# A change to a kernel

A Trainium2 kernel in raw Bass for eight cores. Each change is traced through the code before it is run; then its result is given, and at the end why.

## The inputs

From the reference program:

~~~python
D_MODEL = 1024
BATCH = 1
SEQ = 1024
DEPTH = 1
CHUNK = 64
Q_BLOCK = 128
HEAD_DIM = 64
N_SB_HEADS = 8
N_FOX_HEADS = 8
SB_WIDTH = N_SB_HEADS * HEAD_DIM
FOX_WIDTH = N_FOX_HEADS * HEAD_DIM
N_BRANCHES = 2
D_FF = 2816
CONV_WIDTH = 3
EPS = 1e-6
OFF_SB = 0
OFF_FOX = OFF_SB + 3 * SB_WIDTH
OFF_FORGET = OFF_FOX + 3 * FOX_WIDTH
OFF_GATE = OFF_FORGET + N_FOX_HEADS
IN_COLS = OFF_GATE + N_BRANCHES * D_MODEL
kernel_name = "hybrid_stickbreak_fox_convffn"
_drawn_inputs = setup_inputs
def setup_inputs(seed: int = 0) -> dict:
    key = jax.random.key(seed)
    ks = jax.random.split(key, 16)
    nrm = lambda k, shape, fan_in: jax.random.normal(k, shape, jnp.float32) * fan_in ** -0.5
    gain = lambda k, shape: 1.0 + 0.1 * jax.random.normal(k, shape, jnp.float32)
    return {
        "x": jax.random.normal(ks[0], (BATCH, SEQ, D_MODEL), jnp.float32),
        "g_mix": gain(ks[1], (DEPTH, D_MODEL)),
        "w_in": nrm(ks[2], (DEPTH, D_MODEL, IN_COLS), D_MODEL),
        "b_forget": jax.random.uniform(ks[3], (DEPTH, N_FOX_HEADS), jnp.float32, 1.0, 5.0),
        "b_gate": 0.01 * jax.random.normal(ks[4], (DEPTH, N_BRANCHES * D_MODEL), jnp.float32),
        "g_q": gain(ks[5], (DEPTH, HEAD_DIM)),
        "g_k": gain(ks[6], (DEPTH, HEAD_DIM)),
        "w_o_sb": nrm(ks[7], (DEPTH, SB_WIDTH, D_MODEL), SB_WIDTH),
        "w_o_fox": nrm(ks[8], (DEPTH, FOX_WIDTH, D_MODEL), FOX_WIDTH),
        "w_out": nrm(ks[9], (DEPTH, D_MODEL, D_MODEL), D_MODEL),
        "g_ffn": gain(ks[10], (DEPTH, D_MODEL)),
        "w_up": nrm(ks[11], (DEPTH, D_MODEL, 2 * D_FF), D_MODEL),
        "conv_w": nrm(ks[12], (DEPTH, CONV_WIDTH, 2 * D_FF), CONV_WIDTH),
        "conv_b": 0.01 * jax.random.normal(ks[13], (DEPTH, 2 * D_FF), jnp.float32),
        "w_down": nrm(ks[14], (DEPTH, D_FF, D_MODEL), D_FF),
    }
def setup_inputs(seed=0):
    import zlib
    import numpy as np
    out = dict(_drawn_inputs(seed))
    spreads = {}
    factors = {'b_gate': 25.936, 'g_q': 3.476, 'g_k': 3.37, 'conv_b': 8.0}
    for name, (base, spread) in spreads.items():
        noise = np.random.default_rng([zlib.crc32(name.encode()), seed]).standard_normal(out[name].shape)
        drawn = base * np.exp(spread * noise) if base else spread * noise
        out[name] = __import__('jax').numpy.asarray(drawn.astype(out[name].dtype))
    for name, factor in factors.items():
        out[name] = (out[name] * factor).astype(out[name].dtype)
    return out
~~~

## The kernel

This version passes the check below. Parts that the changes do not touch are left out, as marked.

~~~python
from contextlib import ExitStack
import concourse.bass as bass
from concourse import mybir
F32 = mybir.dt.float32
F32R = mybir.dt.float32r
ALU = mybir.AluOpType
ACT = mybir.ActivationFunctionType
NCORES = 8
P = 128
S = 1024
D = 1024
H = 8
# ... lines 13 to 16 left out
KT = D // P
TB = S // P
# ... lines 19 to 21 left out
T = P + HALO
OWN0 = S - T
PAIRS = H // 2
# ... lines 25 to 27 left out
SB, FX = 0, 1
# ... lines 29 to 38 left out
ORDER = [("v", SB, i) for i in range(4)]
ORDER += [("q", SB, p) for p in range(PAIRS - 1)]
for _p in range(PAIRS):
    ORDER += [("k", _p), ("q", FX, _p)] + [("q", SB, PAIRS - 1)] * (_p == 0)
ORDER += [("k", PAIRS)]
ORDER += [("v", FX, i) for i in range(4)]
for _p in range(3):
    ORDER += [("k", PAIRS + 1 + _p)] + [("gate", 3 * _p + j) for j in range(3)]
ORDER += [("gate", m) for m in range(9, 2 * KT)]
ORDER += [("branch", m) for m in range(KT)] + [("out", m) for m in range(KT)]
for _f in range(FT + DOWN_LAG):
    if _f < FT:
        ORDER += [("up", 0, _f), ("up", 1, _f)]
    if _f >= DOWN_LAG:
        ORDER += [("down", _f - DOWN_LAG)]
NW = len(ORDER)
WIDX = {key: w for w, key in enumerate(ORDER)}
Q_AT = {key[1:]: n for n, key in enumerate(key for key in ORDER if key[0] == "q")}
Q_GROUPS = [(SB, 0, PAIRS - 1), (SB, PAIRS - 1, PAIRS), (FX, 0, PAIRS)]
GATE_BANK = [0, 0, 1] * 3 + [m % 2 for m in range(2 * KT - 9)]
ITEMS = []
for _i in range(4):
    ITEMS += [("x", 2 * _i), ("w", _i), ("x", 2 * _i + 1)]
ITEMS += [("w", w) for w in range(4, NW)]
ITEM_OF_W = {n: i for i, (kind, n) in enumerate(ITEMS) if kind == "w"}
ITEM_OF_X = {n: i for i, (kind, n) in enumerate(ITEMS) if kind == "x"}
def whole(w):
    return ORDER[w][0] in ("q", "gate", "branch", "out", "up")
SPLIT = [w for w in range(NW) if not whole(w)]
FIRST_DOWN = SPLIT.index(WIDX["down", 0])
def slot_of(w):
    if whole(w):
        return None
    n = SPLIT.index(w)
    if n >= FIRST_DOWN:
        late = (n - FIRST_DOWN) % (KT + RING)
        return ("ring", (FIRST_DOWN + late - RING - 2) % RING) if late < RING else ("x", late - RING)
    if RING <= n < RING + 2:
        return ("keys", n - RING)
    return ("ring", n if n < RING else (n - RING - 2) % RING)
PREV = [max([u for u in range(w) if slot_of(u) and slot_of(u) == slot_of(w)], default=None) for w in range(NW)]
LATE_ITEM = [ITEM_OF_W[WIDX["out", RAWS]], ITEM_OF_W[WIDX["up", 0, 0]] + RAWS + 1]
LOAN_ITEM, LOAN_END = ITEM_OF_W[WIDX["v", FX, 0]], ITEM_OF_W[WIDX["gate", 14]]
RAW, _free = [], list(range(RAWS))
for _i in range(len(ITEMS)):
    if _i == LOAN_ITEM:
        LOAN = _free.pop(0)
    if _i == LOAN_END:
        _free.insert(0, LOAN)
    if _i in LATE_ITEM:
        _free.insert(0, RAWS + LATE_ITEM.index(_i))
    RAW.append(_free.pop(0))
    _free.append(RAW[-1])
RAW_PREV = [max([j for j in range(i) if RAW[j] == RAW[i]], default=None) for i in range(len(ITEMS))]
LOAN_PREV = max(j for j in range(LOAN_ITEM) if RAW[j] == LOAN)
RAW_FILLS = [sum(RAW[j] == RAW[i] for j in range(i + 1)) for i in range(len(ITEMS))]
def splitter(i):
# ... lines 96 to 102 stand in the diff
LOW_COUNT = [sum(splitter(j) == splitter(i) for j in range(i + 1)) for i in range(len(ITEMS))]
def unit_index(a):
    return a if a < SB_HALO else a - 1
def build(nc, xt, wall, cols_in, mats_in, hmask_in, pad_in, out):
    cum_dram = nc.dram_tensor("neg_cum_forget", (H, S), F32, kind="Internal").ap()
    with ExitStack() as ctx:
        def sb(name, shape, dt=F32):
            return ctx.enter_context(nc.sbuf_tensor(name, shape, dt))
        def ps(name):
            return ctx.enter_context(nc.psum_tensor(name, [P, 2 * HALF], F32))
        def sem(name):
            return ctx.enter_context(nc.semaphore(name))
        raw = [sb(f"raw{j}", [P, W])[:] for j in range(RAWS)]
        ring_h = [sb(f"ring_h{j}", [P, W], F32R) for j in range(RING)]
        ring_l = [sb(f"ring_l{j}", [P, W], F32R) for j in range(RING)]
        x_scaled = sb("own_x_scaled", [P, KT, T])
        xhl = sb("x_split", [P, KT, 2, S], F32R)
        v_t = sb("v_split", [P, TB * H * 2 * HD], F32R)
        v = v_t[:].rearrange("p (t h s d) -> p t h s d", t=TB, h=H, s=2)
        kk = sb("k_split", [P, 4, S], F32R)
        prob_t = sb("prob", [P, 3 * S])
        prob_buf = [prob_t[:, S * j:S * j + S] for j in range(3)]
        pt_t = sb("prob_turned", [P, 2 * KT * T], F32R)
        pt = pt_t[:, 0:4 * HALF].rearrange("p (f k s t) -> p f k s t", f=2, k=4, s=2)
        q_t = sb("q_split", [P, 2 * KT * T], F32R)
        qhl = q_t[:].rearrange("p (m e s t) -> p m e s t", m=PAIRS, e=2, s=2)
        wf = pt_t[:, 0:5 * KT * H].rearrange("p (k r h) -> p k r h", k=KT, r=5)
        pth = sb("halo_prob_turned", [P, TB, 2, HALO * H], F32R)
        rms_t = sb("token_scale", [P, KT * T])
        rms = rms_t[:, 0:S]
        stage_t = sb("stage", [P, KT * T])
        stage = [stage_t[:, HALF * c:HALF * c + HALF] for c in range(2)]
        o_t = sb("attn_out", [P, KT * T])
        o_full = o_t[:].rearrange("p (k t) -> p k t", k=KT)
        cum_t = sb("cum", [P, KT * T])
        cum = cum_t[:, 0:S]
        qf_t = sb("q_full", [P, PAIRS * T])
        qf = qf_t[:].rearrange("p (m t) -> p m t", m=PAIRS)
        norm = sb("norm", [P, PAIRS * T])
        otmp = sb("otmp", [P, 2 * P])
        otmp_h = sb("otmp_halo", [P, PAIRS, 2 * HALO])
        halo_q = sb("halo_queries", [P, 2, HALO_AT + P], F32R)
        rown = sb("own_scale", [P, T])
        cols = sb("cols", [P, NCOLS])
        mats = sb("mats", [P, 2, P])
# ... lines 148 to 156 left out
        gates_by = [t.rearrange("p (m b t) -> p m b t", m=n, b=2)[:, j] for t, n in (
            (prob_t[:, 3 * S - 6 * T:3 * S], 3), (qf_t[:], 2), (rms_t[:, 0:6 * T], 3)) for j in range(n)]
# ... lines 159 to 162 left out
        cum_halo = stage_t[0:2 * H, 0:S]
# ... lines 164 to 166 left out
        x_own = prob_t[:, 0:KT * T].rearrange("p (k t) -> p k t", k=KT)
# ... lines 168 to 180 left out
        halo_low = [prob_t[:, 2 * S:2 * S + HALF], norm[:, 0:HALF]]
        halo_z = [cum_t[0:2 * H, 0:S], sc[FX_HALO % 2][0:2 * H, :]]
        v_bank = [pjb[0], pjb[1], sc[0][:, 0:HALF], sc[0][:, HALF:], sc[1][:, 0:HALF], sc[1][:, HALF:], tp, pjb[0]]
        q_bank = {SB: [sc[1][:, 0:HALF], sc[1][:, HALF:], tp, pjb[1]], FX: [pjb[0]] * PAIRS}
# ... lines 185 to 195 left out
        own_scaled, q_scaled, q_high, q_low = (sem(n) for n in ("own_scaled", "q_scaled", "q_high", "q_low"))
# ... lines 197 to 208 left out
        hp_turned, hp_high, hp_low, hpv_done, hq_act, hq_dve, hq_picked, h_half, h_osum, h_odone = (sem(n) for n in (
            "hp_turned", "hp_high", "hp_low", "hpv_done", "hq_act", "hq_dve", "hq_picked", "h_half", "h_osum", "h_odone"))
        g_scaled, g_sig = sem("g_scaled"), sem("g_sig")
        y_mul, y_add = sem("y_mul"), sem("y_add")
        x_own_in, x2_done, x2_sq, ss_added, ss2, r2_ln, r2_done = (sem(n) for n in (
            "x_own_in", "x2_done", "x2_sq", "ss_added", "ss2", "r2_ln", "r2_done"))
# ... lines 215 to 218 left out
        def parts(w):
            kind, j = slot_of(w)
            if kind == "ring":
                return ring_h[j][:], ring_l[j][:]
            if kind == "keys":
# ... lines 224 to 227 left out
        def split_ready(eng, w):
            eng.wait_ge(*low_done(ITEM_OF_W[w]))
# ... lines 230 to 233 left out
        def norm_bank(p):
            return turn_bank[0] if p == PAIRS else pjb
        def heads_of(p):
            a = 2 * p if p < PAIRS else 2 * p + 1
            return a, a + 1
        def scores_of(a):
            return halo_z[(SB_HALO, FX_HALO).index(a)] if a in (SB_HALO, FX_HALO) else sc[a % 2][:]
        def halo_picked():
            return tp[:, 0:H * 33].rearrange("p (m e x) -> p m e x", e=2, x=33)[:, :, :, 0:32:8]
        def branch_of(a):
            return SB if a <= SB_HALO else FX
        def k_slot(a):
            u = unit_index(a)
            return 2 * (u // 2 % 2) + u % 2
        def k_split_at(a, c):
            u = unit_index(a)
            return 4 * (u // 2) + 2 * c + u % 2 + 1
        def rows_of(a):
            lo, hi = slice(0, HD), slice(HD, P)
            return (lo, hi) if unit_index(a) % 2 == 0 else (hi, lo)
        block = ctx.enter_context(nc.Block())
        @block.sync
        def _(sp):
            def load(i):
                j = RAW_PREV[i]
                if j is not None:
                    if splitter(j):
                        sp.wait_ge(*low_done(j))
                    else:
                        sp.wait_ge(w_used, ITEMS[j][1] + 1)
                    if ITEMS[j][0] == "x":
                        sp.wait_ge(squared, ITEMS[j][1] + 1)
                elif i >= RAWS:
                    sp.wait_ge(w_used, WIDX["out", 0] if RAW[i] == RAWS else WIDX["up", 0, 0])
                if i == LOAN_END:
                    sp.wait_ge(score_free, SB_HALO + H)
                kind, n = ITEMS[i]
                sp.dma_start(raw[RAW[i]], xt[n] if kind == "x" else wall[n]).then_inc(raw_in[RAW[i]], 16)
            sp.dma_start(cols[:], cols_in).then_inc(cols_sem, 16)
            for i in range(3):
                load(i)
            sp.dma_start(mats[:], mats_in[:, 0:2, :]).then_inc(mats_sem, 16)
            sp.dma_start(stage_t[:, 0:2 * P].rearrange("p (a b) -> p a b", a=2), mats_in[:, 2:4, :]).then_inc(masks_sem, 16)
            sp.dma_start(hmask[:], hmask_in).then_inc(masks_sem, 16)
            sp.dma_start(o_t[0:H, 0:S], pad_in).then_inc(pad_sem, 16)
            for i in range(3, len(ITEMS)):
# ... lines 280 to 288 stand in the diff
            sp.wait_ge(stored[1], 16)
        @block.gpsimd
        def _(pool):
            pool.memset(ones[:], 1.0).then_inc(ones_set, 1)
            pool.memset(halo_q[:].bitcast(F32), 0.0).then_inc(halo_q_set, 1)
            pool.wait_ge(mats_sem, 16)
            pool.tensor_copy(identr[:], ident).then_inc(const_r, 1)
            pool.wait_ge(masks_sem, 32)
            pool.tensor_copy(maskr[:], stage_t[:, 0:2 * P].rearrange("p (a b) -> p a b", a=2)).then_inc(const_r, 1)
            def halo_queries(p):
                pool.wait_ge(q_low, 3 if p >= PAIRS else 2 if p == PAIRS - 1 else 1)
                if p:
                    pool.wait_ge(halo_scored, p)
                else:
                    pool.wait_ge(halo_q_set, 1)
                for e in range(2):
                    at = halo_q[:, e, HALO_AT:HALO_AT + 64].rearrange("p (s k n) -> p s k n", s=2, n=8)[:, :, 0:HALO, 0]
                    o = pool.tensor_copy(at, qhl[:, p % PAIRS, e, :, 0:HALO].bitcast(F32))
                o.then_inc(halo_q_in, 1)
# ... lines 308 to 321 stand in the diff
                i = ITEM_OF_W[w]
                pe.wait_ge(raw_in[RAW[i]], 16 * RAW_FILLS[i])
                for kt in kts:
                    if ready:
                        ready(kt)
                    mm = pe.matmul(o[:, 0:T], raw[RAW[i]][:, kt * P:(kt + 1) * P], moving[:, kt, :], start=kt == first, stop=kt == last)
                return mm
            def v_step(o, t, kt, hi, lo, start, stop):
                xh, xl = (xhl[:, kt, s, t * P:(t + 1) * P] for s in range(2))
                pe.matmul(o, xh, hi, start=start, stop=False)
                pe.matmul(o, xh, lo, start=False, stop=False)
                return pe.matmul(o, xl, hi, start=False, stop=stop)
            def v_sb(t, kts):
                for kt in kts:
                    hi, lo = (a[:, HALF * (kt % 2):HALF * (kt % 2) + HALF] for a in parts(kt // 2))
                    mm = v_step(v_bank[t], t, kt, hi, lo, kt == 0, kt == KT - 1)
                    if t == TB - 1 and kt % 2 == 1:
                        mm.then_inc(w_used, 1)
                return mm
            def forget(o, c):
                for kt in range(KT):
                    for part in range(2):
                        mm = pe.matmul(o[0:5 * H, :], wf[:, kt, :, :], xhl[:, kt, part, HALF * c:HALF * c + HALF],
                                       start=kt == 0 and part == 0, stop=kt == KT - 1 and part == 1)
                mm.then_inc(forget_done, 1)
            def queries(br, p):
                w = WIDX["q", br, p]
                pe.wait_ge(own_scaled, KT)
                plain(q_bank[br][p], w, range(KT), x_scaled).then_inc(w_used, 1)
            def keys(p, c, kts):
                w = WIDX["k", p]
                split_ready(pe, w)
                hi, lo = (t.rearrange("p (k n) -> p k n", k=KT) for t in parts(w))
                for kt in kts:
                    xh, xl = (xhl[:, kt, s, HALF * c:HALF * c + HALF] for s in range(2))
                    pe.matmul(pjb[c], hi[:, kt, :], xh, start=kt == 0, stop=False)
                    pe.matmul(pjb[c], hi[:, kt, :], xl, start=False, stop=False)
                    mm = pe.matmul(pjb[c], lo[:, kt, :], xh, start=False, stop=kt == KT - 1)
                if kts[-1] == KT - 1:
                    mm.then_inc((k_half, w_used)[c], 1)
            def keys_norm(p, c):
                pe.wait_ge(k_sq, 2 * (p - PAIRS) + c + 1)
                if p == PAIRS:
                    pe.wait_ge(pt_high, 2 * H - 2)
                    pe.wait_ge(pt_low, 2 * H - 2)
                pe.matmul(norm_bank(p)[c], head_ones, norm[:, 0:HALF], start=True, stop=True).then_inc(k_norm, 1)
# ... lines 368 to 373 left out
            def score(a):
                u, br = unit_index(a), branch_of(a)
                group = 3 if br == FX else 2 if u == 2 * PAIRS - 2 or u == 2 * PAIRS - 1 else 1
# ... lines 377 to 390 left out
                pe.matmul(o[:, S - P:S], identr[:], maskr[:, br, :], start=False, stop=True).then_inc(scored, 1)
# ... lines 392 to 444 left out
            def halo_pick(br):
# ... lines 446 to 450 left out
                mm.then_inc(hq_picked, 1)
            def v_fx(n, kts=range(KT)):
                hh, t = divmod(n, TB)
                w = WIDX["v", FX, 2 * hh]
# ... lines 455 to 472 left out
            def gate(m):
                w = WIDX["gate", m]
                if m < 9 and m % 3 != 1:
                    pe.wait_ge(k_ln, 2 * (m // 3 + 1) + 1 + GATE_BANK[m])
                else:
                    pe.wait_ge(g_scaled, max(n for n in range(m) if GATE_BANK[n] == GATE_BANK[m]) + 1)
                plain(pjb[GATE_BANK[m]], w, range(KT), x_scaled).then_inc(w_used, 1)
            pe.wait_ge(ones_set, 1)
            for n in range(WARM):
                pe.matmul(pv[:, 0:P], ones[:], ones[:], start=True, stop=True)
            pe.wait_ge(w_high, 2)
            for part in range(3):
                if part == 1:
                    pe.wait_ge(*low_done(ITEM_OF_X[0]))
                elif part == 2:
                    split_ready(pe, 0)
                for t in range(6):
                    pe.matmul(v_bank[t], xhl[:, 0, part % 2, t * P:(t + 1) * P], parts(0)[part // 2][:, 0:HALF], start=part == 0, stop=False)
            for kt in range(1, KT):
                pe.wait_ge(*low_done(ITEM_OF_X[kt]))
                split_ready(pe, kt // 2)
                for t in range(6):
                    mm = v_sb(t, [kt])
                    if kt == KT - 1:
                        mm.then_inc(v_done, 1)
            pe.wait_ge(sq_added, KT - 1)
            pe.wait_ge(ones_set, 1)
            for t in range(TB):
                mm = pe.matmul(pv[:, t:t + 1], prob_buf[2][:, t * P:(t + 1) * P], ones[:, 0:1], start=True, stop=True)
            mm.then_inc(col_summed, 1)
            v_sb(6, range(KT)).then_inc(v_done, 1)
            pe.wait_ge(wf_low, 1)
            pe.wait_ge(col_ln, 1)
            forget(pv, 0)
            pe.wait_ge(v_low, 1)
            v_sb(7, range(KT))
            pe.wait_ge(v_low, 4)
            for c in range(2):
                mm = pe.matmul(sc[0][:, HALF * c:HALF * c + HALF], ones[:], prob_buf[2][:, HALF * c:HALF * c + HALF], start=True, stop=True)
            mm.then_inc(row_summed, 1)
            forget(pjb[1], 1)
            for p in range(PAIRS - 1):
                pe.wait_ge(v_low, 5 + p)
                queries(SB, p)
            pe.wait_ge(const_r, 2)
            for p in range(PAIRS):
# ... lines 519 to 527 stand in the diff
                else:
                    pe.wait_ge(k_staged, 2 * p)
                    pe.wait_ge(q_scaled, Q_AT[SB, PAIRS - 1] + 1)
                keys(p, 1, range(6))
                if p:
                    turn(a)
                keys(p, 1, range(6, KT))
                pe.wait_ge(k_staged, 2 * p + 1)
                queries(FX, p)
                if p:
                    values(a)
                    turn(b)
                if p == 0:
                    pe.wait_ge(k_staged, 2)
                    queries(SB, PAIRS - 1)
                for n, u in enumerate(heads_of(p)):
# ... lines 544 to 554 stand in the diff
            keys(PAIRS, 1, range(6, KT))
            queries_norm()
            v_fx(0)
            values(a)
            turn(b)
            v_fx(1)
            values(b)
            v_fx(2)
            halo_weigh(SB)
            keys_norm(PAIRS, 0)
            v_fx(3)
            halo_values(SB)
            keys_norm(PAIRS, 1)
            v_fx(4)
            halo_pick(SB)
            for n in range(5, TB):
                v_fx(n)
            pe.wait_ge(v_low, TB + 6)
            score_pair(PAIRS)
            for n in range(TB, 2 * TB):
                v_fx(n)
            for p in range(PAIRS + 1, 2 * PAIRS):
                a, b = heads_of(p - 1)
                g = 3 * (p - PAIRS - 1)
                if p == PAIRS + 1:
                    pe.wait_ge(v_low, 3 * TB - 1)
                else:
                    pe.wait_ge(g_scaled, g - 1)
                keys(p, 0, range(KT))
                turn(a)
                if p == PAIRS + 1:
                    pe.wait_ge(v_low, 3 * TB)
                else:
                    pe.wait_ge(g_scaled, g)
                keys(p, 1, range(4))
                keys_norm(p, 0)
                keys(p, 1, range(4, 6))
                values(a)
                keys(p, 1, range(6, KT))
                turn(b)
                gate(g)
                keys_norm(p, 1)
                gate(g + 1)
                values(b)
                gate(g + 2)
                score_pair(p)
            a, b = heads_of(2 * PAIRS - 1)
            gate(9)
            gate(10)
            turn(a)
            gate(11)
            values(a)
            turn(b)
            gate(12)
            values(b)
            gate(13)
            gate(14)
            halo_weigh(FX)
            gate(15)
            halo_values(FX)
            def branch(m, br):
                w = WIDX["branch", m]
# ... lines 617 to 627 left out
            branch(0, SB)
            halo_pick(FX)
            for m in range(1, 3):
                branch(m, SB)
            for m in range(KT):
                if m >= 3:
                    branch(m, SB)
                branch(m, FX).then_inc(w_used, 1)
            def output(m, kts):
                w = WIDX["out", m]
# ... lines 638 to 654 left out
            def up(f, kts=range(KT)):
                for c in range(2):
                    w = WIDX["up", c, f]
# ... lines 658 to 668 left out
            def down(f):
                w = WIDX["down", f]
# ... lines 671 to 695 left out
        def _(act):
            high_at = [0]
            def square(i):
                w = ITEMS[i][1]
                act.activation(x_scaled[:, w, :], raw[RAW[i]][:, OWN0:S], ACT.Copy, scale=cols[:, CG_MIX + w:CG_MIX + w + 1]).then_inc(own_scaled, 1)
# ... lines 701 to 703 left out
            def high_to(n):
                for i in range(high_at[0], n):
# ... lines 706 to 710 left out
                    kind, w = ITEMS[i]
                    t = raw[RAW[i]]
                    if kind == "x":
                        act.activation(xhl[:, w, 0, :], t, ACT.Copy, scale=cols[:, CG_MIX + w:CG_MIX + w + 1]).then_inc(w_high, 1)
                    else:
                        if PREV[w] is not None:
                            act.wait_ge(w_used, PREV[w] + 1)
                        elif slot_of(w)[0] == "x":
                            act.wait_ge(w_used, WIDX["branch", 0])
# ... lines 720 to 723 left out
            def high_through(*key):
                high_to(ITEM_OF_W[WIDX[key]] + 1)
            def v_out(br, n):
# ... lines 727 to 737 left out
                else:
                    act.wait_ge(w_used, WIDX["v", FX, 2 * hh] + 2)
# ... lines 740 to 742 left out
            def q_out(group):
                br, first, end = Q_GROUPS[group]
                if br == SB:
                    act.wait_ge(q_scaled, Q_AT[SB, end - 1] + 1)
# ... lines 747 to 753 left out
            def k_out(p, c):
                if p < PAIRS:
                    act.wait_ge(k_staged, 2 * p + c + 1)
                else:
                    act.wait_ge(k_normed, 2 * (p - PAIRS) + c + 1)
                if p >= 2:
                    act.wait_ge(halo_scored, p - 1)
                for a in heads_of(p):
                    r = rows_of(a)[0]
                    act.activation(kk[r, k_slot(a), HALF * c:HALF * c + HALF], stage[c][r, :], ACT.Copy).then_inc(k_high, 1)
# ... lines 764 to 795 left out
            def load_cum(x):
                act.wait_ge(cum_stored, 16)
                if x < H:
# ... lines 799 to 804 left out
                    act.dma_start(cum_buf[x % 2], cum_dram[x:x + 1, :].to_broadcast([P, S])).then_inc(cum_in[x % 2], 16)
# ... lines 806 to 824 left out
            def half_sum(a):
                u = unit_index(a)
                own, other = rows_of(a)
                act.wait_ge(pv_used, 2 * u + 2)
                if u >= 2:
                    act.wait_ge(o_done, u - 1)
                act.activation(otmp[own, :], values_bank[u % 2][other, :], ACT.Copy).then_inc(half_out, 1)
# ... lines 832 to 847 left out
            def halo_out(br):
                act.wait_ge(hq_picked, br + 1)
# ... lines 850 to 872 left out
            high_through("k", 0)
# ... lines 874 to 885 left out
            k_out(0, 0)
            high_through("k", 1)
            k_out(0, 1)
            for p in range(1, PAIRS):
# ... lines 890 to 892 left out
                if p > 1:
                    half_sum(a - 1)
# ... lines 895 to 897 left out
                k_out(p, 0)
                high_through("k", p + 1)
                turn_out(a)
                sb_end(b)
                k_out(p, 1)
                half_sum(a)
# ... lines 904 to 909 left out
            half_sum(a - 1)
            halo_lows(SB)
            act.wait_ge(q_scaled, 2 * PAIRS)
            act.activation(norm[:], qf_t[:], ACT.Square).then_inc(q_sq, 1)
            sb_exp(b)
            sb_ln(b)
            sb_end(a)
            high_through("v", FX, 1)
            sb_exp(SB_HALO)
            turn_out(a)
            sb_ln(SB_HALO)
            sb_end(b)
            act.wait_ge(q_norm, 1)
            act.activation(norm[:, 0:2 * T], tp[:, 0:2 * T], ACT.Ln, scale=1.0 / HD, bias=eps)
            act.activation(norm[:, 2 * T:4 * T], pv[:, 0:2 * T], ACT.Ln, scale=1.0 / HD, bias=eps).then_inc(q_ln, 1)
            act.wait_ge(q_ln, 1)
            act.activation(norm[:], norm[:], ACT.Exp, scale=-0.5).then_inc(q_inv, 1)
            half_sum(a)
            turn_out(b)
            high_through("v", FX, 2)
            sb_end(SB_HALO)
            half_sum(b)
            k_square(PAIRS, 0)
            halo_weights(SB)
            k_inverse(PAIRS, 0)
            q_out(2)
            load_cum(0)
            load_cum(1)
            k_out(PAIRS, 0)
            k_square(PAIRS, 1)
            halo_copy(SB)
            k_inverse(PAIRS, 1)
            k_out(PAIRS, 1)
            for n in range(2 * TB):
                if n == 2:
                    halo_out(SB)
                if n in (10, 13):
                    fx_weights(heads_of(PAIRS)[n // 13])
                v_out(FX, n)
                if n in (5, 8):
                    high_through(*(("v", FX, 3), ("k", PAIRS + 1))[n // 8])
            for p in range(PAIRS + 1, 2 * PAIRS):
                a, b = heads_of(p - 1)
                if p > PAIRS + 1:
                    fx_weights(a)
                if p > PAIRS + 1:
                    fx_weights(b)
                k_square(p, 0)
                turn_out(a)
# ... lines 959 to 971 stand in the diff
            fx_weights(b)
            turn_out(a)
# ... lines 974 to 982 stand in the diff
                act.activation(gates[m], gates[m], ACT.Sigmoid, bias=cols[:, n:n + 1]).then_inc(g_sig, 1)
            halo_weights(FX)
            for m in range(6):
                sigmoid(m)
            halo_copy(FX)
# ... lines 988 to 993 stand in the diff
            def channels_out(m):
                act.wait_ge(x2_done, m + 1)
                act.activation(h2[:, m, :], x2[:, m, :], ACT.Copy, scale=cols[:, CG_FFN + m:CG_FFN + m + 1]).then_inc(h2_done, 1)
                if m >= 2:
                    act.wait_ge(ss_added, max(m - 2, 1))
                act.activation(sq2[m % 2], x2[:, m, :], ACT.Square).then_inc(x2_sq, 1)
            for m in range(KT):
                channels_out(m)
            act.wait_ge(ss2, 1)
            act.activation(r2, out_bank[0][:, 0:T], ACT.Ln, scale=1.0 / D, bias=eps).then_inc(r2_ln, 1)
            act.wait_ge(r2_ln, 1)
            act.activation(r2, r2, ACT.Exp, scale=-0.5).then_inc(r2_done, 1)
            def conv_start(f):
                act.wait_ge(u_normed, f + 1)
                if f >= 2:
                    act.wait_ge(a_full, f - 1)
                for c in range(2):
                    n = c * FT + f
                    act.activation(u_conv_t[f % 2][:, c, :], u_full[f % 2][:, c, HALO:T], ACT.Identity,
                                   scale=cols[:, C_TAP[2] + n:C_TAP[2] + n + 1], bias=cols[:, C_CONV_B + n:C_CONV_B + n + 1]).then_inc(u_tap2, 1)
            def silu(f):
                act.wait_ge(u_conv, 2 * f + 1)
                act.activation(u_conv_t[f % 2][:, 0, :], u_conv_t[f % 2][:, 0, :], ACT.Silu).then_inc(u_silu, 1)
            def act_out(f):
                act.wait_ge(a_full, f + 1)
                act.activation(act_t[:, f, 0, :], act_full[f % 2], ACT.Copy).then_inc(a_high, 1)
            def tail_items(f):
                return min(ITEM_OF_W[WIDX["up", 1, f]] + TAIL_LEAD, len(ITEMS))
            for f in range(FT):
                if f:
                    if f == 1:
                        act.preload_act_table_set("silu_and_others")
                    silu(f - 1)
                conv_start(f)
                if f:
                    act_out(f - 1)
                high_to(tail_items(f))
            silu(FT - 1)
            act_out(FT - 1)
            high_to(len(ITEMS))
            act.wait_ge(half_done, 1)
            act.activation(out_t[:, 0:HALF], tv[:, 0:HALF], ACT.Copy).then_inc(out_copied[0], 1)
            act.wait_ge(out_copied[0], 1)
            act.dma_start(out[:, 0:HALF], out_t[:, 0:HALF]).then_inc(stored[0], 16)
            act.wait_ge(stored[0], 16)
        @block.vector
        def _(dve):
            low_at = [0]
            def low_to(n):
                for i in range(low_at[0], n):
                    if splitter(i) != "vector":
                        continue
                    kind, w = ITEMS[i]
                    t = raw[RAW[i]]
                    dve.wait_ge(w_high, HIGH_COUNT[i])
                    if kind == "x":
# ... lines 1050 to 1055 left out
            def low_through(*key):
                low_to(ITEM_OF_W[WIDX[key]] + 1)
            def v_out(br, n):
# ... lines 1059 to 1061 left out
                dve.wait_ge(v_high, n + 1 + (TB if br == FX else 0))
                dve.scalar_tensor_tensor(out=v[:, t, h, 1, :], in0=src.rearrange("p (h d) -> p h d", d=HD), scalar=rcol[:, t:t + 1],
                                         in1=v[:, t, h, 0, :].bitcast(F32), op0=ALU.mult, op1=ALU.subtract).then_inc(v_low, 1)
            def q_full(br, p):
                dve.wait_ge(w_used, WIDX["q", br, p] + 1)
                if br == FX:
                    dve.wait_ge(q_low, 1 if p < PAIRS - 1 else 2)
                dve.scalar_tensor_tensor(out=qf[:, p, :], in0=q_bank[br][p][:, 0:T], scalar=HD ** -0.5 if br == SB else 1.0, in1=rown[:],
                                         op0=ALU.mult, op1=ALU.mult).then_inc(q_scaled, 1)
# ... lines 1071 to 1078 left out
            def k_full(p, c):
                if c:
                    dve.wait_ge(w_used, WIDX["k", p] + 1)
# ... lines 1082 to 1089 left out
            def k_out(p, c):
                for a in heads_of(p):
                    own, other = rows_of(a)
                    half = slice(HALF * c, HALF * c + HALF)
                    dve.wait_ge(k_high, k_split_at(a, c))
                    dve.tensor_tensor(kk[other, k_slot(a), half], stage[c][own, :], kk[own, k_slot(a), half].bitcast(F32),
                                      ALU.subtract).then_inc(k_low, 1)
# ... lines 1097 to 1152 left out
            def halo_mask(br):
                s = halo_z[br][:, OWN0:S]
# ... lines 1155 to 1162 left out
            def halo_copy(br):
                dve.wait_ge(hpv_done, 2 * br + 2)
                dve.tensor_copy(prob((SB_HALO, FX_HALO)[br])[0:4 * H, HALF:S], pv[0:4 * H, :]).then_inc(hq_dve, 1)
# ... lines 1166 to 1172 left out
            def gate(m):
                dve.wait_ge(w_used, WIDX["gate", m] + 1)
                if m == 0:
                    dve.wait_ge(hq_picked, 1)
                dve.tensor_tensor(gates[m], pjb[GATE_BANK[m]][:, 0:T], rown[:], ALU.mult).then_inc(g_scaled, 1)
# ... lines 1178 to 1197 left out
            dve.tensor_copy(rown[:], rms[:, OWN0:S]).then_inc(own_scale, 1)
            dve.wait_ge(own_scale, 1)
            low_through("k", 0)
# ... lines 1201 to 1213 left out
            k_out(0, 0)
            k_full(0, 1)
            k_out(0, 1)
            q_full(FX, 0)
# ... lines 1218 to 1223 left out
            dve.tensor_tensor(cum[0:H, :], cum[0:H, :], o_t[0:H, 0:S], ALU.add).then_inc(f_dve, 1)
            for p in range(1, PAIRS):
# ... lines 1226 to 1229 left out
                    head_out(a - 1)
                k_full(p, 0)
                sb_sum(b)
                sb_log(b)
                turn_out(a)
                k_full(p, 1)
                k_out(p, 0)
                k_out(p, 1)
                q_full(FX, p)
                head_out(a)
                turn_out(b)
                if p == 1:
                    q_out(1)
            a, b = heads_of(PAIRS - 1)
            sb_sum(a)
            sb_log(a)
            head_out(a - 1)
            halo_sum(SB)
            halo_mask(SB)
            k_full(PAIRS, 0)
            sb_sum(b)
            sb_log(b)
            turn_out(a)
            k_full(PAIRS, 1)
            sb_sum(SB_HALO)
            head_out(a)
            turn_out(b)
            sb_log(SB_HALO)
            dve.wait_ge(q_inv, 1)
            dve.wait_ge(gq_set, 1)
            dve.scalar_tensor_tensor(out=qf_t[:], in0=qf_t[:], scalar=gqs, in1=norm[:], op0=ALU.mult, op1=ALU.mult).then_inc(q_normed, 1)
            head_out(b)
            halo_weights(SB)
            k_normal(PAIRS, 0)
            q_out(2)
            k_out(PAIRS, 0)
            halo_copy(SB)
            k_normal(PAIRS, 1)
            k_out(PAIRS, 1)
            a, b = heads_of(PAIRS)
            for n in range(2 * TB):
                if n == 2:
                    halo_out(SB)
                if n in (9, 12):
                    fx_bias((a, b)[n // 12])
                if n in (11, 14):
                    fx_weights((a, b)[n // 14])
                v_out(FX, n)
                if n == 5:
                    low_through("v", FX, 3)
            for p in range(PAIRS + 1, 2 * PAIRS):
                a, b = heads_of(p - 1)
                g = 3 * (p - PAIRS - 1)
                if p > PAIRS + 1:
                    fx_bias(a)
                    fx_bias(b)
                    fx_weights(a)
                    fx_weights(b)
                k_full(p, 0)
                turn_out(a)
                k_normal(p, 0)
                k_out(p, 0)
                k_full(p, 1)
                head_out(a)
                turn_out(b, [0])
# ... lines 1295 to 1303 stand in the diff
            fx_bias(b)
            fx_weights(a)
            gate(9)
            fx_weights(b)
            turn_out(a)
            gate(10)
            halo_sum(FX)
            halo_mask(FX)
            head_out(a)
# ... lines 1313 to 1320 stand in the diff
            gate(14)
            gate(15)
            halo_copy(FX)
            halo_out(FX)
            for m in range(KT):
                t = y_tmp[m % 4]
                dve.wait_ge(w_used, WIDX["branch", m] + 1)
                dve.wait_ge(g_sig, 2 * m + 2)
                dve.tensor_tensor(t, trio[m % 3][:, :, 0:T], gates_by[m], ALU.mult).then_inc(y_mul, 1)
                dve.wait_ge(y_mul, m + 1)
                dve.tensor_tensor(mix[:, m, :], t[:, 0, :], t[:, 1, :], ALU.add).then_inc(y_add, 1)
            dve.wait_ge(x_own_in, 16)
            def square_sum(m):
                dve.wait_ge(x2_sq, m + 1)
                if m:
                    if m > 1:
                        dve.wait_ge(ss_added, m - 1)
                    dve.tensor_tensor(sq2[2], sq2[2] if m > 1 else sq2[0], sq2[m % 2], ALU.add).then_inc(ss_added, 1)
            for m in range(KT):
                dve.wait_ge(w_used, WIDX["out", m] + 1)
                dve.tensor_tensor(x2[:, m, :], out_bank[m % 6][:, 0:T], x_own[:, m, :], ALU.add).then_inc(x2_done, 1)
                if m:
                    square_sum(m - 1)
            square_sum(KT - 1)
            def act_product(f):
                u = u_conv_t[f % 2]
                dve.wait_ge(u_silu, f + 1)
                dve.wait_ge(u_conv, 2 * f + 2)
                if f >= 2:
                    dve.wait_ge(a_low, f - 1)
                dve.tensor_tensor(act_full[f % 2], u[:, 0, :], u[:, 1, :], ALU.mult).then_inc(a_full, 1)
            def act_low(f):
                dve.wait_ge(a_high, f + 1)
                dve.tensor_tensor(act_t[:, f, 1, :], act_full[f % 2], act_t[:, f, 0, :].bitcast(F32), ALU.subtract).then_inc(a_low, 1)
            def tail_items(f):
                return min(ITEM_OF_W[WIDX["up", 1, f]] + TAIL_LEAD, len(ITEMS))
            for f in range(FT):
                s, u = u_full[f % 2], u_conv_t[f % 2]
                dve.wait_ge(w_used, WIDX["up", 1, f] + 1)
                dve.wait_ge(r2_done, 1)
                dve.tensor_tensor(s, trio[f % 3][:, :, 0:T], r2.unsqueeze(1).broadcast_to([P, 2, T]), ALU.mult).then_inc(u_normed, 1)
                if f:
                    act_product(f - 1)
                for c in range(2):
                    n = c * FT + f
                    dve.wait_ge(u_tap2, 2 * f + c + 1)
# ... lines 1367 to 1379 left out
def kernel(x, g_mix, w_in, b_forget, b_gate, g_q, g_k, w_o_sb, w_o_fox, w_out, g_ffn, w_up, conv_w, conv_b, w_down):
# ... lines 1381 to 1394 left out
    for n, key in enumerate(ORDER):
# ... lines 1396 to 1405 left out
        elif key[0] == "gate":
            wall[n] = columns(win, off_gate + P * (KT * (key[1] % 2) + key[1] // 2))
        elif key[0] == "branch":
# ... lines 1409 to 1435 left out
    def given(name, shape):
        return nc.dram_tensor(name, shape, F32, kind="ExternalInput").ap()
    out = nc.dram_tensor("out", (P, D), F32, kind="ExternalOutput").ap()
    build(nc, given("in_xt", (KT, P, S)), given("in_wall", (NW, P, W)), given("in_cols", (P, NCOLS)), given("in_mats", (P, 4, P)),
          given("in_hmask", (2 * H, 2, T)), given("in_pad", (H, S)), out)
    x_t = a["x"][0].T
    in_maps = []
    for c in range(NCORES):
        n = P * (c + 1)
        xt = np.zeros((D, S), np.float32)
        xt[:, S - n:] = x_t[:, 0:n]
        pad = np.zeros((H, S), np.float32)
        pad[:, 0:S - n] = NEG
        in_maps.append({"in_xt": xt.reshape(KT, P, S), "in_wall": wall, "in_cols": cols, "in_mats": mats, "in_hmask": hmask, "in_pad": pad})
    r = run_bass_kernel_spmd(nc, in_maps, core_ids=list(range(NCORES)))
    return np.concatenate([r.results[c]["out"] for c in range(NCORES)], axis=0).reshape(1, S, D)
~~~

## The check

Each version is built for the chip and then run in the instruction-level simulator with its race detector on. The run must end, and the outputs must be finite and agree with the reference within bounds. A version can fail by a data race, a semaphore race, a deadlock, NaN or inf, wrong values, a read of memory that it has not written, or a refusal by the build. The simulator fills memory that was never written with NaN and refuses most reads of bytes that still belong to an earlier tile. The race detector takes semaphore waits and drains, with what follows from them, as order. Queue order serves between TensorE's matmuls and transposes, except in the row-tile case below; on another engine it does not order a compute instruction's write after an earlier compute instruction's read, whatever the distance. It also counts as data races, when nothing orders them, two engines on one PSUM bank and 32-partition quadrant, reads included; two matmuls from different row tiles of one tiling mode into one bank and quadrant; and two Pool instructions in which different Q7 cores both read or both write the same 16 partitions, the cores being counted from each operand's start partition. A wait on an engine's compute instruction covers its earlier compute instructions. Most reads of SBUF or PSUM bytes last written under another tensor's name are refused, padding included.

## Change 1, to the kernel above

~~~diff
--- before.py
+++ after.py
@@ -96,7 +96,7 @@
     kind, n = ITEMS[i]
     if kind == "w" and whole(n):
         return None
-    if kind == "x" or n < 4 or n >= WIDX["branch", 0] or ORDER[n] in (("k", 0), ("v", FX, 3)):
+    if kind == "x" or n < 4 or n >= WIDX["branch", 0] or ORDER[n][0:2] == ("k", 0) or n > WIDX["v", FX, 2]:
         return "vector"
     return "pool"
 HIGH_COUNT = [sum(splitter(j) is not None for j in range(i + 1)) for i in range(len(ITEMS))]
@@ -280,9 +280,6 @@
                 if i == ITEM_OF_W[WIDX["k", 2]]:
                     sp.wait_ge(f_dve, 3)
                     sp.dma_start(cum_dram[:, :], cum[0:H, :]).then_inc(cum_stored, 16)
-                if i == ITEM_OF_W[WIDX["out", 1]]:
-                    sp.wait_ge(hq_picked, 2)
-                    sp.dma_start(x_own, xt[:, :, OWN0:S].rearrange("k p t -> p k t")).then_inc(x_own_in, 16)
                 load(i)
             sp.wait_ge(out_copied[1], 1)
             sp.dma_start(out[:, HALF:D], out_t[:, HALF:D]).then_inc(stored[1], 16)
@@ -308,14 +305,14 @@
             for i, (kind, w) in enumerate(ITEMS):
                 if splitter(i) == "pool":
                     hi, lo = parts(w)
-                    if ORDER[w][0] == "k" and ORDER[w][1] > PAIRS:
-                        halo_queries(ORDER[w][1] - 1)
                     pool.wait_ge(w_high, HIGH_COUNT[i])
                     pool.tensor_tensor(lo, raw[RAW[i]], hi.bitcast(F32), ALU.subtract).then_inc(low_g, 1)
                     if ORDER[w][0] == "k" and ORDER[w][1] < PAIRS:
                         halo_queries(ORDER[w][1] - 1)
-                    if ORDER[w] in (("k", PAIRS - 1), ("k", 2 * PAIRS - 1)):
-                        halo_queries(ORDER[w][1])
+                    if ORDER[w] == ("k", PAIRS - 1):
+                        halo_queries(PAIRS - 1)
+            for p in range(PAIRS, 2 * PAIRS):
+                halo_queries(p)
         @block.tensor
         def _(pe):
             def plain(o, w, kts, moving, ready=None, first=0, last=KT - 1):
@@ -519,9 +516,12 @@
                 a, b = heads_of(p - 1)
                 if p == 0:
                     pe.wait_ge(v_low, TB)
-                else:
-                    pe.wait_ge(q_scaled, Q_AT[FX, p - 1] + 1)
-                keys(p, 0, range(KT))
+                if p < 2:
+                    if p:
+                        pe.wait_ge(q_scaled, Q_AT[FX, 0] + 1)
+                    keys(p, 0, range(KT))
+                else:
+                    keys(p, 0, range(1, KT))
                 if p == 0:
                     pe.wait_ge(f_summed, 2)
                     pe.wait_ge(row_ln, 1)
@@ -544,11 +544,12 @@
                     score(u)
                     if p and not n:
                         score_halo(p - 1)
+                        pe.wait_ge(q_scaled, Q_AT[FX, p] + 1)
+                        keys(p + 1, 0, range(1))
                         values(b)
             score_halo(PAIRS - 1)
             a, b = heads_of(PAIRS - 1)
-            pe.wait_ge(q_scaled, 2 * PAIRS)
-            keys(PAIRS, 0, range(KT))
+            keys(PAIRS, 0, range(1, KT))
             pe.wait_ge(k_staged, 2 * PAIRS)
             keys(PAIRS, 1, range(6))
             turn(a)
@@ -959,13 +960,13 @@
                 k_inverse(p, 0)
                 k_out(p, 0)
                 half_sum(a)
+                if p + 1 < 2 * PAIRS:
+                    high_through("k", p + 1)
                 k_square(p, 1)
                 turn_out(b)
                 k_inverse(p, 1)
+                k_out(p, 1)
                 half_sum(b)
-                k_out(p, 1)
-                if p + 1 < 2 * PAIRS:
-                    high_through("k", p + 1)
             a, b = heads_of(2 * PAIRS - 1)
             load_cum(H)
             fx_weights(a)
@@ -974,9 +975,9 @@
             halo_lows(FX)
             half_sum(a)
             turn_out(b)
+            half_sum(b)
             fx_weights(FX_HALO)
             act.preload_act_table_set("sigmoid_and_others")
-            half_sum(b)
             def sigmoid(m):
                 n = CB_GATE + KT * (m % 2) + m // 2
                 act.wait_ge(g_scaled, m + 1)
@@ -988,6 +989,7 @@
             for m in range(6, 12):
                 sigmoid(m)
             halo_out(FX)
+            act.dma_start(x_own, xt[:, :, OWN0:S].rearrange("k p t -> p k t")).then_inc(x_own_in, 16)
             for m in range(12, 2 * KT):
                 sigmoid(m)
             act.preload_act_table_set("natural_log_exp_and_others")
@@ -1295,9 +1297,11 @@
                 gate(g)
                 turn_out(b, [1])
                 k_normal(p, 1)
+                k_out(p, 1)
                 gate(g + 1)
-                k_out(p, 1)
                 head_out(b)
+                if p + 1 < 2 * PAIRS:
+                    low_through("k", p + 1)
                 gate(g + 2)
             a, b = heads_of(2 * PAIRS - 1)
             fx_bias(a)
@@ -1313,8 +1317,8 @@
             turn_out(b)
             gate(11)
             fx_bias(FX_HALO)
+            gate(12)
             head_out(b)
-            gate(12)
             fx_weights(FX_HALO)
             gate(13)
             halo_weights(FX)
~~~

### Trace

1. The hunks, in diff order.
- `splitter`: splits with `n > WIDX["v", FX, 2]` go to "vector". This moves the low halves of `("k", 5)`, `("k", 6)`, `("k", 7)`, since the gates there are whole.
- Sync: the `x_own` load and its `hq_picked` wait are removed.
- Pool: `halo_queries(4..7)` move behind all Pool splits.
- - Tensor: for pairs 2 and 3, `keys(p, 0, ...)` is cut. Its kt 0 part is issued in the previous pair's score loop, into `pjb[0]`.
- Tensor: `keys(PAIRS, 0)` is cut the same way.
- Scalar loop over p = 5..7: `high_through("k", p + 1)` moves before `k_square(p, 1)`, and `k_out(p, 1)` before `half_sum(b)`.
- Scalar: `half_sum(b)` moves ahead of `fx_weights(FX_HALO)`.
- Scalar: the `x_own` load is issued after `halo_out(FX)`.
- Vector loop: `k_out(p, 1)` moves earlier, and `low_through("k", p + 1)` is added after `head_out(b)`.
- Vector: `gate(12)` and `head_out(b)` swap.

2. The split assignment, with numbers. `ORDER` runs `("k", 4)`, `("v", FX, 0..3)`, `("k", 5)`, three gates, `("k", 6)`, three gates, `("k", 7)`, and more gates. Before, `("k", 5..7)` fell through to "pool". Now `n > WIDX["v", FX, 2]` makes `("v", FX, 3)` and keys 5, 6 and 7 "vector". `ORDER[n][0:2] == ("k", 0)` selects the same entry as before, because key tuples have two members. Pool keeps keys 1 to 4 and `("v", FX, 0..2)`. `LOW_COUNT` is recomputed from `splitter`, so the counts follow the new owners.

3. Does Pool still order its halo copies? `halo_queries(3)` follows the split of `("k", 3)`, and waits for `halo_scored` 3. `score_halo(2)` is issued in pair 3 before the new `keys(4, 0, range(1))`, so the split of `("k", 4)` behind `halo_queries(3)` can be reached. `halo_queries(4)` wants `q_low` 3 and `halo_scored` 4, and no Pool split stands behind it any more. This place does not block.

4. Does the early kt 0 matmul overwrite `pjb[0]` while Vector reads it? In pair p = 1, `queries(FX, 1)` last wrote `q_bank[FX]`, which is `pjb[0]`. The new line `pe.wait_ge(q_scaled, Q_AT[FX, p] + 1)` waits for the Vector read in `q_full(FX, 1)`. On Vector, `k_full(1, 0)` stands before that, and a wait covers earlier instructions. `start=kt == 0` falls in the early call and the second starts at kt 1, so the eight steps form one group. `split_ready` is called in both. For the last trip, p = 3, the early call is for `("k", 4)` and the later one is `keys(PAIRS, 0, range(1, KT))`. What the lines left out of `turn` and `score_halo` write is not printed; the printed lines between show no other writer of `pjb[0]`.

5. Can that wait close a cycle? `q_full(FX, p)` on Vector comes after `turn_out(a)`, `k_full(p, 1)` and both `k_out` calls, and before `head_out(a)` and `turn_out(b)`. Tensor has already issued `turn(a)`, `keys(p, 1)`, `queries(FX, p)`, `values(a)` and `turn(b)` by then. `values(b)` is behind the wait, but the printed Vector order does not need it before `q_full(FX, p)`. No cycle here.

6. Who now does the low half of `("k", 5)`, and when? Vector splits only when `low_to` is called. In the forget-branch values loop the call is `if n == 5: low_through("v", FX, 3)`. `low_through` runs `low_to(ITEM_OF_W[WIDX[key]] + 1)`, so it ends just after the `("v", FX, 3)` item. `("k", 5)` is the very next weight in `ORDER`, hence the next item, and is not included. The remaining trips of that loop, n = 6 to 15, hold no further `low_through`.

7. The next Vector call is the added one, `low_through("k", p + 1)`, in the loop over `range(PAIRS + 1, 2 * PAIRS)`, which is 5, 6, 7. At p = 5 it would cover items up to `("k", 6)`, and so `("k", 5)` too. It stands after `head_out(b)`. Ahead of it in the same trip Vector issues `k_full(5, 0)`, `turn_out(a)`, `k_normal(5, 0)`, `k_out(5, 0)`, `k_full(5, 1)`, `head_out(a)`, `turn_out(b, [0])` and `gate(0)`.

8. Can Vector get past those without key 5's low half? `k_full(5, 1)` has the printed line `dve.wait_ge(w_used, WIDX["k", p] + 1)`. The weight count reaches that value through `mm.then_inc((k_half, w_used)[c], 1)` at the end of `keys(5, 1, range(6, KT))`. In Tensor's stream `keys(5, 0, range(KT))` stands before it and opens with `split_ready(pe, w)`, that is `pe.wait_ge(*low_done(ITEM_OF_W[w]))`. The matmuls also read `lo` of this key, which the item's owner, now Vector, must write.

9. Could `w_used` reach the value another way? The weights after key 5 are gates, branches, outputs and so on, and Tensor uses them behind `keys(5, 0)` in its own stream. Earlier uses count only earlier weights, as `WIDX["v", FX, 3] + 1` equals `WIDX["k", 5]`. So the count stops one short. The body of `low_done` is left out; Pool no longer splits item `("k", 5)`, since its loop tests `splitter(i) == "pool"`, and so cannot supply it. Scalar's `high_through("k", PAIRS + 1)` at n = 8 writes only the high half.

10. The cycle is therefore closed: Tensor waits in `keys(5, 0)` for Vector's split of key 5, and Vector waits in `k_full(5, 1)`, if not already in `k_full(5, 0)`, for Tensor to finish `keys(5, 1)`. The Trainium skill (Debugging Trainium Hangs) names an unsatisfiable set of semaphore waits as a usual cause of a hang.

11. The remaining places lie later. `x_own` on Scalar follows `halo_out(FX)`, which waits for `hq_picked` 2, the same guard as the removed Sync wait. For p = 5 and 6, `low_through("k", p + 1)` comes before the next trip's `k_full`, so keys 6 and 7 would be in time. The `k_out(p, 1)` move keeps its order after `k_normal(p, 1)`. The swap of `gate(12)` and `head_out(b)` is past the stop.

12. Weighing: the early matmul of step 4 shows an ordering line for its bank. The missing Vector split of key 5 does not depend on the schedule, as Tensor stops at a printed wait and Vector at the printed one in `k_full(5, 1)`, if not already in `k_full(5, 0)`. The forecast is a hang at the start of pair 5's keys.

Verdict before the run: it deadlocks (chance of passing: 4 in 100).

### Result

The version deadlocked.

~~~text
DeadlockException: Deadlock detected!
simulate(): machine quiescent with 52 timeline(s) still parked — deadlock:
  core 0 I-130: parked on SemWait { wait: SyncWait { sync_type: semaphore, id: 109, ant_name: Some("low_v"), wait_mode: sem_ge_imm, wait_value: Some(15), wait_reg: None }, receive_overhead_ns: 0 }
  core 0 I-1845: parked on SemWait { wait: SyncWait { sync_type: semaphore, id: 109, ant_name: Some("low_v"), wait_mode: sem_ge_imm, wait_value: Some(15), wait_reg: None }, receive_overhead_ns: 29 }
~~~

## Trying a fix

Steps 6 to 10 found this. `low_v` 15 is Vector's fifteenth split: eight x items, four ("v", SB) weights, ("k", 0), ("v", FX, 3), then ("k", 5). Vector must perform it before `k_full(5, 0)`; beside Scalar's n = 8 high split fits.

~~~diff
--- before.py
+++ after.py
@@ -1280,4 +1280,6 @@
                 if n == 5:
                     low_through("v", FX, 3)
+                if n == 8:
+                    low_through("k", PAIRS + 1)
             for p in range(PAIRS + 1, 2 * PAIRS):
                 a, b = heads_of(p - 1)
~~~

Scalar issues the high half of key 5 after `v_out(FX, 8)`, and Vector now waits for it after its own `v_out(FX, 8)`, so neither needs the other's later values. Counts and space are unchanged, and keys 6 and 7 keep their calls. What remains is a second fault behind the first: the early kt 0 group in `pjb[0]`, the earlier high splits against raw slot reuse, or the `gate(12)` swap over left-out lines. Chance of passing: 80 in 100.

The patched version passed the check.

The pass confirms that Vector's split of key 5 was the missing step; the patched version was not run on a chip. The patch cures the fault and gives up no part of the change, but `v_out(FX, 9)` and later Vector work now stand behind that split. By the printed lines the call could also stand just before the pairs loop; that was not run. The cause's "before `k_full(5, 0)`" rests on left-out lines: the printed wait, under `if c:`, is in `k_full(5, 1)`. The other hunks were not tested alone.

## Why change 1 failed

A semaphore wait can be met only if the instruction that raises the count does not itself stand behind that wait. The Trainium skill (Debugging Trainium Hangs) lists an unsatisfiable set of waits as a cause of hangs. Before the change Pool split key 5 in its own stream, so that split did not stand behind Vector's `k_full` calls for key 5.

On a chip. The waits can never be met by the code as written, so a chip would be harmed too. Not run there.

The trace in hindsight. The forecast was right. Steps 6 to 10 decided it: the split handed to Vector, the call that ends one item early, and the `w_used` wait in front of the next call. Step 4 rested on left-out lines of `turn` and `score_halo`, and step 9 on the left-out `low_done`, which the message supports. The patched version keeps the early matmul, the Pool reordering and the moved `x_own` load, so the doubts of steps 3 to 5 and 11 caused no failure in the simulator.

To carry over. When a change hands a work item to another engine, find the call on the new engine that issues that very item, and check that no wait in front of it depends on the item's own result.
